# Rework of the small PE steps in the SSD branch (time steps, cumulative decay, group RMS) and of the channel-mean matmuls of the conformer LayerNorm

A Trainium2 kernel in Tile, reviewed for correctness before it was run.

## The reference

~~~python
import math
import jax, jax.numpy as jnp
from jax import lax
import numpy as np
D_MODEL = 1024
BATCH = 1
SEQ = 1024
DEPTH = 1
CONV_DIM = D_MODEL
CONV_KERNEL = 31
SSM_EXPAND = 2
SSM_DIM = SSM_EXPAND * D_MODEL
SSM_HEAD_DIM = 64
SSM_HEADS = SSM_DIM // SSM_HEAD_DIM
SSM_GROUPS = 4
SSM_STATE = 128
SSM_CONV = 4
SSM_CHUNK = 128
SSM_BC = 2 * SSM_GROUPS * SSM_STATE
FFN_DIM = 2816
FFN_CONV = 3
DN_ALPHA = (2 * DEPTH) ** 0.25
DN_BETA = (8 * DEPTH) ** -0.25
LN_EPS = 1e-5
RMS_EPS = 1e-5
IN_SIZES = (2 * CONV_DIM, SSM_DIM, SSM_DIM + SSM_BC, SSM_HEADS, D_MODEL, D_MODEL)
IN_DIM = sum(IN_SIZES)
kernel_name = "hybrid_conformer_ssd_deepnorm"
def layer_norm(x, g, b):
    xf = x.astype(jnp.float32)
    mu = jnp.mean(xf, axis=-1, keepdims=True)
    var = jnp.mean(jnp.square(xf - mu), axis=-1, keepdims=True)
    return ((xf - mu) * lax.rsqrt(var + LN_EPS) * g.astype(jnp.float32)
            + b.astype(jnp.float32)).astype(x.dtype)
def causal_dwconv(x, w, b):
    k = w.shape[0]
    y = lax.conv_general_dilated(
        x, w[:, None, :].astype(x.dtype), window_strides=(1,),
        padding=[(k - 1, 0)], dimension_numbers=("NWC", "WIO", "NWC"),
        feature_group_count=x.shape[-1])
    return y + b.astype(x.dtype)
def split_in(u):
    idx = [int(v) for v in np.cumsum(IN_SIZES)[:-1]]
    return jnp.split(u, idx, axis=-1)
def conformer_branch(u_glu, dw_w, dw_b, ln_g, ln_b, w_out):
    a, g = jnp.split(u_glu, 2, axis=-1)
    v = a * jax.nn.sigmoid(g)
    v = causal_dwconv(v, dw_w, dw_b)
    v = jax.nn.silu(layer_norm(v, ln_g, ln_b))
    return v @ w_out
def ssd_chunked(x, dt, a_head, bm, cm):
    b, t, h, p = x.shape
    g, n = bm.shape[2], bm.shape[3]
    r = h // g
    L = SSM_CHUNK
    c = t // L
    xs = (x * dt[..., None]).reshape(b, c, L, g, r, p)
    a = (dt * a_head).reshape(b, c, L, g, r).transpose(0, 1, 3, 4, 2)
    bc = bm.reshape(b, c, L, g, n)
    cc = cm.reshape(b, c, L, g, n)
    a_cs = jnp.cumsum(a, axis=-1)
    seg = a_cs[..., :, None] - a_cs[..., None, :]
    causal = jnp.tril(jnp.ones((L, L), dtype=bool))
    decay = jnp.where(causal, jnp.exp(jnp.where(causal, seg, 0.0)), 0.0)
    cb = jnp.einsum("bclgn,bcsgn->bcgls", cc, bc)
    y_diag = jnp.einsum("bcgrls,bcsgrp->bclgrp", cb[:, :, :, None] * decay, xs)
    decay_states = jnp.exp(a_cs[..., -1:] - a_cs)
    states = jnp.einsum("bclgn,bcgrl,bclgrp->bcgrpn", bc, decay_states, xs)
    chunk_decay = jnp.exp(a_cs[..., -1])
    def step(carry, inp):
        s_c, d_c = inp
        return d_c[..., None, None] * carry + s_c, carry
    init = jnp.zeros((b, g, r, p, n), states.dtype)
    _, prev = lax.scan(step, init, (jnp.moveaxis(states, 1, 0),
                                    jnp.moveaxis(chunk_decay, 1, 0)))
    prev = jnp.moveaxis(prev, 0, 1)
    y_off = jnp.einsum("bclgn,bcgrpn,bcgrl->bclgrp", cc, prev, jnp.exp(a_cs))
    return (y_diag + y_off).reshape(b, t, h, p)
def ssd_branch(z, xbc, dt_raw, conv_w, conv_b, dt_bias, a_log, d_skip, norm_w, w_out):
    bsz, t, _ = z.shape
    xbc = jax.nn.silu(causal_dwconv(xbc, conv_w, conv_b))
    gn = SSM_GROUPS * SSM_STATE
    xs = xbc[..., :SSM_DIM]
    bm = xbc[..., SSM_DIM:SSM_DIM + gn].reshape(bsz, t, SSM_GROUPS, SSM_STATE)
    cm = xbc[..., SSM_DIM + gn:].reshape(bsz, t, SSM_GROUPS, SSM_STATE)
    dt = jax.nn.softplus(dt_raw.astype(jnp.float32) + dt_bias.astype(jnp.float32))
    a_head = -jnp.exp(a_log.astype(jnp.float32))
    xh = xs.reshape(bsz, t, SSM_HEADS, SSM_HEAD_DIM).astype(jnp.float32)
    y = ssd_chunked(xh, dt, a_head, bm.astype(jnp.float32), cm.astype(jnp.float32))
    y = y + xh * d_skip.astype(jnp.float32)[:, None]
    yg = (y.reshape(bsz, t, SSM_DIM) * jax.nn.silu(z.astype(jnp.float32)))
    yg = yg.reshape(bsz, t, SSM_GROUPS, SSM_DIM // SSM_GROUPS)
    yg = yg * lax.rsqrt(jnp.mean(jnp.square(yg), axis=-1, keepdims=True) + RMS_EPS)
    yn = (yg.reshape(bsz, t, SSM_DIM) * norm_w.astype(jnp.float32)).astype(z.dtype)
    return yn @ w_out
def conv_ffn(h, w_up, dw_w, dw_b, w_down):
    u = causal_dwconv(h @ w_up, dw_w, dw_b)
    gate, val = jnp.split(u, 2, axis=-1)
    return (jax.nn.silu(gate) * val) @ w_down
def setup_inputs(seed: int = 0) -> dict:
    key = jax.random.key(seed)
    ks = jax.random.split(key, 32)
    f32 = jnp.float32
    nrm = lambda k, shape, s: (jax.random.normal(k, shape, f32) * s).astype(f32)
    gain = lambda k, shape: 1.0 + 0.05 * jax.random.normal(k, shape, f32)
    small = lambda k, shape: 0.02 * jax.random.normal(k, shape, f32)
    dt0 = jnp.exp(jax.random.uniform(ks[12], (DEPTH, SSM_HEADS), f32)
                  * (math.log(0.1) - math.log(0.001)) + math.log(0.001))
    return {
        "x": jax.random.normal(ks[0], (BATCH, SEQ, D_MODEL), f32),
        "ln_in_g": gain(ks[1], (D_MODEL,)),
        "ln_in_b": small(ks[2], (D_MODEL,)),
        "w_in": nrm(ks[3], (DEPTH, D_MODEL, IN_DIM), D_MODEL ** -0.5),
        "conv_dw_w": nrm(ks[4], (DEPTH, CONV_KERNEL, CONV_DIM), CONV_KERNEL ** -0.5),
        "conv_dw_b": small(ks[5], (DEPTH, CONV_DIM)),
        "conv_ln_g": gain(ks[6], (DEPTH, CONV_DIM)),
        "conv_ln_b": small(ks[7], (DEPTH, CONV_DIM)),
        "w_conv_out": nrm(ks[8], (DEPTH, CONV_DIM, D_MODEL), DN_BETA * CONV_DIM ** -0.5),
        "ssm_conv_w": nrm(ks[9], (DEPTH, SSM_CONV, SSM_DIM + SSM_BC), SSM_CONV ** -0.5),
        "ssm_conv_b": small(ks[10], (DEPTH, SSM_DIM + SSM_BC)),
        "ssm_dt_bias": dt0 + jnp.log(-jnp.expm1(-dt0)),
        "ssm_a_log": jnp.log(jax.random.uniform(ks[13], (DEPTH, SSM_HEADS), f32, 1.0, 16.0)),
        "ssm_d": gain(ks[14], (DEPTH, SSM_HEADS)),
        "ssm_norm_w": gain(ks[15], (DEPTH, SSM_DIM)),
        "w_ssm_out": nrm(ks[16], (DEPTH, SSM_DIM, D_MODEL), DN_BETA * SSM_DIM ** -0.5),
        "w_o": nrm(ks[17], (DEPTH, D_MODEL, D_MODEL), DN_BETA * D_MODEL ** -0.5),
        "ln1_g": gain(ks[18], (DEPTH, D_MODEL)),
        "ln1_b": small(ks[19], (DEPTH, D_MODEL)),
        "w_ffn_up": nrm(ks[20], (DEPTH, D_MODEL, 2 * FFN_DIM), DN_BETA * D_MODEL ** -0.5),
        "ffn_dw_w": nrm(ks[21], (DEPTH, FFN_CONV, 2 * FFN_DIM), FFN_CONV ** -0.5),
        "ffn_dw_b": small(ks[22], (DEPTH, 2 * FFN_DIM)),
        "w_ffn_down": nrm(ks[23], (DEPTH, FFN_DIM, D_MODEL), DN_BETA * FFN_DIM ** -0.5),
        "ln2_g": gain(ks[24], (DEPTH, D_MODEL)),
        "ln2_b": small(ks[25], (DEPTH, D_MODEL)),
    }
def reference(x, ln_in_g, ln_in_b, w_in, conv_dw_w, conv_dw_b, conv_ln_g, conv_ln_b,
              w_conv_out, ssm_conv_w, ssm_conv_b, ssm_dt_bias, ssm_a_log, ssm_d,
              ssm_norm_w, w_ssm_out, w_o, ln1_g, ln1_b, w_ffn_up, ffn_dw_w, ffn_dw_b,
              w_ffn_down, ln2_g, ln2_b):
    h = layer_norm(x, ln_in_g, ln_in_b)
    for l in range(DEPTH):
        u = h @ w_in[l]
        u_glu, z, xbc, dt_raw, gate_a, gate_b = split_in(u)
        y_a = conformer_branch(u_glu, conv_dw_w[l], conv_dw_b[l], conv_ln_g[l],
                               conv_ln_b[l], w_conv_out[l])
        y_b = ssd_branch(z, xbc, dt_raw, ssm_conv_w[l], ssm_conv_b[l], ssm_dt_bias[l],
                         ssm_a_log[l], ssm_d[l], ssm_norm_w[l], w_ssm_out[l])
        mix = (jax.nn.sigmoid(gate_a) * y_a + jax.nn.sigmoid(gate_b) * y_b) @ w_o[l]
        h = layer_norm(DN_ALPHA * h + mix, ln1_g[l], ln1_b[l])
        ffn = conv_ffn(h, w_ffn_up[l], ffn_dw_w[l], ffn_dw_b[l], w_ffn_down[l])
        h = layer_norm(DN_ALPHA * h + ffn, ln2_g[l], ln2_b[l])
    return h
_drawn_inputs = setup_inputs
def setup_inputs(seed=0):
    import zlib
    import numpy as np
    out = dict(_drawn_inputs(seed))
    spreads = {}
    factors = {'ln_in_b': 2.68,
     'conv_dw_b': 8.0,
     'conv_ln_g': 8.0,
     'conv_ln_b': 43.425,
     'ssm_conv_b': 8.0,
     'ssm_d': 8.0,
     'ssm_norm_w': 6.706,
     'ln1_b': 2.833,
     'ffn_dw_b': 8.0,
     'ln2_b': 2.812}
    for name, (base, spread) in spreads.items():
        noise = np.random.default_rng([zlib.crc32(name.encode()), seed]).standard_normal(out[name].shape)
        drawn = base * np.exp(spread * noise) if base else spread * noise
        out[name] = __import__('jax').numpy.asarray(drawn.astype(out[name].dtype))
    for name, factor in factors.items():
        out[name] = (out[name] * factor).astype(out[name].dtype)
    return out
~~~

## The kernel before

This version passed the check below.

Parts that the change does not touch are left out, as marked.

~~~python
from contextlib import ExitStack
import concourse.bass as bass
import concourse.tile as tile
from concourse import mybir
from concourse.masks import make_identity, make_lower_triangular, make_upper_triangular
from concourse._compat import with_exitstack
F32 = mybir.dt.float32
F32R = mybir.dt.float32r
AF = mybir.ActivationFunctionType
ALU = mybir.AluOpType
AX = mybir.AxisListType
PSUM = bass.MemoryType.PSUM
DRAM = bass.MemoryType.DRAM
P = 128
D = 1024
T = 1024
HALF = 512
KD = D // P
FF = 2816
NF = FF // P
KC = 31
LEAD = 8
HEADS = 32
GROUPS = 4
HP = 64
ALPHA = 2.0 ** 0.25
EPS = 1e-5
PC_DTB = 0
PC_CW = 1
PC_CB = PC_CW + 8 * KC
PC_LG = PC_CB + 8
PC_LB = PC_LG + 8
PC_SW = PC_LB + 8
PC_SB = PC_SW + 24 * 4
PC_FW = PC_SB + 24
PC_FB = PC_FW + 44 * 3
PC_N = PC_FB + 44
RW_ING, RW_INB, RW_1G, RW_1B, RW_2G, RW_2B = (i * D for i in range(6))
RW_AL = 6 * D
RW_N = RW_AL + HEADS
CT_A, CT_G, CT_X, CT_B, CT_C, CT_DT, CT_GA, CT_GB = 0, 8, 16, 32, 36, 40, 41, 49
CT_N = 57
# ... lines 43 to 57 left out
):
    nc = tc.nc
    V, A, G, TE, SY = nc.vector, nc.scalar, nc.gpsimd, nc.tensor, nc.sync
    def pool(name, bufs=1, **kw):
        return tc.tile_pool(name=name, bufs=bufs, reuse_waits="tile", **kw)
    const = ctx.enter_context(tc.tile_pool(name="const", bufs=1))
    big = ctx.enter_context(tc.tile_pool(name="big", bufs=2))
    wst = ctx.enter_context(tc.tile_pool(name="wst", bufs=3))
    wsp = ctx.enter_context(tc.tile_pool(name="wsp", bufs=3))
    dram = ctx.enter_context(tc.tile_pool(name="scr", bufs=1, space=DRAM))
    pacc = ctx.enter_context(tc.tile_pool(name="pacc", bufs=4, space=PSUM))
    psm = ctx.enter_context(tc.tile_pool(name="psm", bufs=4, space=PSUM))
    n_ps = [0]
    def bank(which):
        n_ps[0] += 1
        pl, tag = (pacc, "acc") if which else (psm, "sm")
        return pl.tile([P, 512], F32, tag=tag, name=f"{tag}{n_ps[0]}")
    ident = const.tile([P, P], F32, name="ident")
    make_identity(nc, ident)
    edge = ctx.enter_context(pool("edge", side="right"))
    edge.tile([P, 56], F32, name="edge")
    mean_stack = ExitStack()
    mean_w = mean_stack.enter_context(pool("mean", side="right")).tile([P, P], F32, name="mean_w")
    V.memset(mean_w, 1.0 / D)
    state_stack = ExitStack()
    statep = state_stack.enter_context(pool("states", side="right"))
    upper = statep.tile([P, P], F32, name="upper")
    make_upper_triangular(nc, upper, 1.0, diag=True)
    later = statep.tile([P, P], F32, name="later")
    make_lower_triangular(nc, later, 1.0, diag=False)
    ones = statep.tile([P, P], F32, name="ones")
    V.memset(ones, 1.0)
    eps = const.tile([P, 1], F32, name="eps")
    V.memset(eps, EPS)
    pc = const.tile([P, PC_N + 88], F32, name="pc")
    a_log = statep.tile([P, HEADS], F32, name="a_log")
    nskip = statep.tile([P, 2, 16], F32, name="nskip")
    pick = statep.tile([P, 4, 4], F32, name="pick")
    V.memset(pick, 0.0)
    for c in range(4):
        V.memset(pick[:, c, c : c + 1], 1.0)
    u_halo = statep.tile([P, 24, 3], F32, name="u_halo")
    G.memset(u_halo, 0.0)
    v_halo = statep.tile([P, 8, KC - 1], F32, name="v_halo")
    G.memset(v_halo, 0.0)
    fold = statep.tile([2 * HEADS, HEADS], F32, name="fold")
    V.tensor_add(fold, ident[: 2 * HEADS, :HEADS], ident[: 2 * HEADS, HEADS : 2 * HEADS])
    states = [statep.tile([P, HALF], F32, name=f"state{g}") for g in range(GROUPS)]
    dts = [statep.tile([P, 4, HEADS], F32, name=n) for n in ("dtv", "wds")]
    edc = statep.tile([P, 2, 4, HEADS], F32, name="edc")
    cums = statep.tile([P, 4, HEADS], F32, name="cums")
    h_scr = [dram.tile([HALF, D], F32, name=f"h_scr{i}") for i in range(2)]
    h1_scr = dram.tile([T, D], F32, name="h1_scr")
    first_scr = [dram.tile([2, P, HALF], F32, name=f"first_scr{j}") for j in range(LEAD)]
    NK = NF // 2
    b11_scr = [dram.tile([P, HALF], F32, name=f"b11_scr{k}") for k in range(NK)]
    b2_scr, t32_scr, t41_scr = (
        [dram.tile([P, T], F32, name=f"{n}_scr{k}") for k in range(NK)] for n in ("b2", "t32", "t41")
    )
    c_scr = [dram.tile([8, P, HALF], F32, name=f"c_scr{i}") for i in range(2)]
    g_scr = [dram.tile([8, P, HALF], F32, name=f"g_scr{i}") for i in range(2)]
    e_scr = [dram.tile([HEADS, HALF], F32, name=f"e_scr{i}") for i in range(2)]
    cum_scr = [dram.tile([GROUPS, 4, 8, P], F32, name=f"cum_scr{i}") for i in range(2)]
    r_scr = [dram.tile([GROUPS, HALF], F32, name=f"r_scr{i}") for i in range(2)]
    y_scr = [dram.tile([8, P, HALF], F32, name=f"y_scr{i}") for i in range(2)]
    def weights(src, name, pl=None, eng=None, bufs=None):
        with tc.high_priority(offset=4000):
            st = wst.tile([P, D], F32, tag="st", name=f"st_{name}")
            SY.dma_start(st, src)
            w = (pl or wsp).tile([P, 2, D], F32R, tag="w", bufs=bufs, name=f"w_{name}")
            A.copy(w[:, 0, :], st)
            (eng or V).tensor_tensor(
                out=w[:, 1, :], in0=st, in1=w[:, 0, :].bitcast(F32), op=ALU.subtract
            )
        return w
    def raw_weights(ct, name):
        st = wst.tile([P, D], F32, tag="st", name=f"st_{name}")
        SY.dma_start(st, wcol[ct])
        return st
    def split_weights(st, name):
        w = wsp.tile([P, 2, D], F32R, tag="w", name=f"w_{name}")
        A.copy(w[:, 0, :], st)
        V.tensor_tensor(
            out=w[:, 1, :], in0=st, in1=w[:, 0, :].bitcast(F32), op=ALU.subtract
        )
        return w
    def weights_side_by_side(st, name):
        w = wsp.tile([P, 2, D], F32R, tag="w", name=f"w_{name}")
        sv = st.rearrange("p (k c) -> p k c", k=KD)[:, :, :HEADS]
        wv = w[:, 0, : KD * 2 * HEADS].rearrange("p (k c) -> p k c", k=KD)
        hi, lo = wv[:, :, :HEADS], wv[:, :, HEADS:]
        A.copy(hi, sv)
        V.tensor_tensor(out=lo, in0=sv, in1=hi.bitcast(F32), op=ALU.subtract)
        return wv
    def big_tile(name):
        return big.tile([P, 2, KD, HALF], F32R, tag="big", name=name)
    def mm3(ps, wa, xa, start, stop, more=False):
        TE.matmul(ps, wa(0), xa(0), start=start, stop=False, skip_group_check=more)
        TE.matmul(ps, wa(0), xa(1), start=False, stop=False, skip_group_check=more)
        TE.matmul(ps, wa(1), xa(0), start=False, stop=stop, skip_group_check=more)
    def project(ps, w, xs):
        for k in range(KD):
# ... lines 160 to 165 left out
            )
    def split_to(dst, j, src):
        A.copy(dst[:, 0, j, :], src)
        V.tensor_tensor(
            out=dst[:, 1, j, :], in0=src, in1=dst[:, 0, j, :].bitcast(F32), op=ALU.subtract
        )
    def transposed(src, q):
        pt = bank(0)
        for i in range(4):
            TE.transpose(
                pt[:, i * P : (i + 1) * P], src[:, (q + i) * P : (q + i + 1) * P], ident
            )
        return pt.rearrange("p (k t) -> p k t", k=4)
    def transpose_to(dst, src, t, k0, n):
        for q in range(0, n, 4):
            pv = transposed(src, q)
            hi = dst[:, 0, k0 + q : k0 + q + 4, t * P : (t + 1) * P]
            lo = dst[:, 1, k0 + q : k0 + q + 4, t * P : (t + 1) * P]
            A.copy(hi, pv)
            V.tensor_tensor(out=lo, in0=pv, in1=hi.bitcast(F32), op=ALU.subtract)
    def row(pl, start, n, name, tag=None):
        r = pl.tile([P, n], F32, tag=tag or name, name=name)
        SY.dma_start(r, prow[start : start + n].partition_broadcast(P))
        return r
    def ln_part(pl, t, st, q):
        V.bn_stats(out=st[:, q, :], in_=t[:, q * 512 : (q + 1) * 512])
    def ln_stats(pl, tiles, name, sts=None):
        n = len(tiles)
        mv = pl.tile([P, n, 2], F32, tag="ln_mv", bufs=2, name=f"mv_{name}")
        rs = pl.tile([P, n], F32, tag="ln_rs", bufs=2, name=f"rs_{name}")
        for i, t in enumerate(tiles):
            if sts:
                st = sts[i]
            else:
                st = pl.tile([P, 2, 6], F32, tag="ln_st", bufs=2, name=f"st_{name}{i}")
                for q in range(2):
                    ln_part(pl, t, st, q)
            V.bn_aggr(out=mv[:, i, :], in_=st)
        A.activation(out=rs, in_=mv[:, :, 1], func=AF.Sqrt, bias=eps)
        V.reciprocal(out=rs, in_=rs)
        return mv, rs
    def ln_apply(t, mv, rs, i, g, b, op=ALU.subtract):
        V.scalar_tensor_tensor(
            out=t, in0=t, scalar=mv[:, i, 0:1], in1=g, op0=op, op1=ALU.mult
# ... lines 210 to 213 left out
    def ln_first():
        hT = big_tile("hT0")
        et = mybir.EngineType
        with pool("lnin0", side="right") as pl:
# ... lines 218 to 220 left out
            ):
                A.activation(out=pl.tile([P, 1], F32, name="warm"), in_=eps, func=AF.Sqrt)
                for t in range(4):
                    xt = pl.tile([P, D], F32, tag="x", bufs=4, name=f"x0_{t}")
# ... lines 225 to 230 left out
                SY.dma_start(pc[:, :PC_N], pcol[:, :PC_N])
                SY.dma_start(a_log, prow[RW_AL : RW_AL + HEADS].partition_broadcast(P))
                SY.dma_start(nskip.rearrange("p i k -> p (i k)"), pcol[:, PC_N:])
                mvs = [pl.tile([P, 1, 2], F32, name=f"mv_in{t}") for t in range(4)]
                rss = [pl.tile([P, 1], F32, name=f"rs_in{t}") for t in range(4)]
                work = pl.tile([P, D], F32, name="ln_work")
                pts = {}
                def stats(t):
                    st = pl.tile([P, 2, 6], F32, name=f"st_in{t}")
                    for q in range(2):
                        ln_part(pl, xts[t], st, q)
                    V.bn_aggr(out=mvs[t][:, 0, :], in_=st)
                    A.activation(out=rss[t], in_=mvs[t][:, :, 1], func=AF.Sqrt, bias=eps)
                def sums(t):
                    mean, var = mvs[t][:, 0, 0:1], mvs[t][:, 0, 1:2]
                    A.activation(out=work, in_=xts[t], func=AF.Identity, accum_out=var)
                    A.mul(mean, var, -1.0 / D)
                    A.activation(out=work, in_=xts[t], func=AF.Square, bias=mean, accum_out=var)
                    A.activation(out=rss[t], in_=var, func=AF.Sqrt, bias=eps, scale=1.0 / D)
                def norm(*ts):
                    for t in ts:
                        V.reciprocal(out=rss[t], in_=rss[t])
                        V.scalar_tensor_tensor(
                            out=xts[t], in0=xts[t], scalar=mvs[t][:, 0, 0:1], in1=gb[0],
                            op0=ALU.subtract if t < 2 else ALU.add, op1=ALU.mult,
                        )
                    for t in ts:
# ... lines 258 to 264 left out
                def hi(t):
                    pts[t] = [transposed(xts[t], q) for q in (0, 4)]
                    for q, pt in zip((0, 4), pts[t]):
                        A.copy(hT[:, 0, q : q + 4, t * P : (t + 1) * P], pt)
                def lo(t):
                    for q, pt in zip((0, 4), pts[t]):
                        ks, ts = slice(q, q + 4), slice(t * P, (t + 1) * P)
                        V.tensor_tensor(
                            out=hT[:, 1, ks, ts], in0=pt, in1=hT[:, 0, ks, ts].bitcast(F32),
                            op=ALU.subtract,
                        )
                pss = [bank(1) for _ in range(3)]
                ws = []
                def columns(i, q, parts):
                    ts = slice(q * 256, (q + 1) * 256)
                    n = len(parts)
                    for m, (a, b) in enumerate(parts):
                        for k in range(KD):
                            if i:
                                w, ps = ws[i][:, a, k * P : (k + 1) * P], pss[i][:, ts]
                            else:
                                w, ps = ws[0][:, k, :], pss[0][: 2 * HEADS, ts]
                            TE.matmul(
                                ps,
                                w,
# ... lines 290 to 317 left out
    def ln_in():
        hT = big_tile("hT1")
        with pool("lnin1", side="right") as pl:
            xts = []
            with tc.high_priority(offset=6000):
                for t in range(4):
                    xt = pl.tile([P, D], F32, tag="x", bufs=4, name=f"x1_{t}")
# ... lines 325 to 333 left out
    def time_steps(pl, hh, ps):
        n2 = 2 * HEADS
        dtc = pl.tile([n2, HALF], F32, tag="yo", bufs=2, name=f"dtc{hh}")
        A.activation(
            out=dtc, in_=ps[:n2, :], func=AF.Identity, bias=pc[:n2, PC_DTB : PC_DTB + 1]
        )
        pt = bank(0)
        for c in range(4):
            TE.matmul(
                pt[:, c * HEADS : (c + 1) * HEADS],
                dtc[:, c * P : (c + 1) * P],
                fold,
                start=True,
                stop=True,
            )
        n = 4 * HEADS
        dtv, wds = (d.rearrange("p c h -> p (c h)") for d in dts)
        work = pl.tile([P, 8 * P], F32, tag="m", bufs=2, name=f"sp{hh}")
        v, s, s2, q, a = (work[:, i * n : (i + 1) * n] for i in range(5))
        ea = work[:, 5 * n : 6 * n + HEADS]
        e = ea[:, :n]
        V.tensor_scalar_mul(ea[:, n:], a_log, -1.0)
        V.tensor_copy(v, pt[:, :n])
        A.activation(out=e, in_=v, func=AF.Abs)
        A.activation(out=ea, in_=ea, func=AF.Exp, scale=-1.0)
        V.tensor_scalar_add(s, e, 2.0)
        V.reciprocal(out=s, in_=s)
# ... lines 361 to 379 left out
        )
        pa = bank(0)
        for c in range(4):
            TE.matmul(
                pa[:HEADS, c * P : (c + 1) * P],
                a[:, c * HEADS : (c + 1) * HEADS],
                upper,
                start=True,
                stop=True,
            )
        eh = pl.tile([HEADS, HALF], F32, tag="yo", bufs=2, name=f"sp_eh{hh}")
        cum = pl.tile([HEADS, HALF], F32, tag="xsd", name=f"sp_cum{hh}")
        A.activation(out=eh, in_=pa[:HEADS], func=AF.Exp)
        V.tensor_copy(cum, pa[:HEADS])
        for g in range(GROUPS):
            G.dma_start(
                cum_scr[hh][g].rearrange("c h l -> h c l"),
                cum[8 * g : 8 * g + 8].rearrange("h (c l) -> h c l", c=4),
            )
        G.dma_start(e_scr[hh], eh)
        pc_t = bank(0)
        for c in range(4):
            TE.matmul(
                pc_t[:, c * HEADS : (c + 1) * HEADS],
                cum[:, c * P : (c + 1) * P],
                ident[:HEADS, :HEADS],
                start=True,
                stop=True,
            )
        V.tensor_copy(cums.rearrange("p c h -> p (c h)"), pc_t[:, :n])
        pe = bank(0)
        for i, m in enumerate((later, ones)):
            TE.matmul(pe[:, i * n : (i + 1) * n], m, a, start=True, stop=True)
        ev = edc.rearrange("p i c h -> p (i c h)")
        A.activation(out=ev, in_=pe[:, : 2 * n], func=AF.Exp)
        V.tensor_mul(wds, dtv, edc[:, 0].rearrange("p c h -> p (c h)"))
    def column(hh, hT, ct):
# ... lines 417 to 419 left out
    def first_columns(hT):
# ... lines 421 to 424 left out
        for j in range(2):
            for k in range(KD):
                TE.matmul(
                    pss[0][: 2 * HEADS],
                    wd[:, k, :],
# ... lines 430 to 436 left out
    def conv4(pl, hh, ps, j):
        u = pl.tile([P, HALF + 3], F32, tag="u", bufs=3, name=f"u{hh}_{j}")
        o = pl.tile([P, HALF], F32, tag="xbc", bufs=12, name=f"xbc{hh}_{j}")
        wc = PC_SW + j * 4
        A.copy(u[:, 3:], ps)
        A.copy(u[:, :3], u_halo[:, j, :])
        A.activation(out=o, in_=ps, func=AF.Identity, scale=pc[:, wc + 3 : wc + 4])
        for k in range(3):
            V.scalar_tensor_tensor(
# ... lines 446 to 452 left out
        if hh == 0:
            A.copy(u_halo[:, j, :], u[:, HALF : HALF + 3])
        A.activation(out=o, in_=o, func=AF.Silu, bias=pc[:, PC_SB + j : PC_SB + j + 1])
        return o
    def glu(pl, hh, hT, i):
        pa, pg = bank(1), bank(1)
        wa = weights(wcol[CT_A + i], f"ga{hh}_{i}")
        project(pa, wa, hT)
        wg = weights(wcol[CT_G + i], f"gg{hh}_{i}")
        project(pg, wg, hT)
        v = pl.tile([P, HALF + KC - 1], F32, tag="v", bufs=4, name=f"v{hh}_{i}")
        s = pl.tile([P, HALF], F32, tag="sig", name=f"sig{hh}_{i}")
        A.activation(out=s, in_=pg, func=AF.Sigmoid)
        A.copy(v[:, : KC - 1], v_halo[:, i, :])
        V.tensor_mul(v[:, KC - 1 :], pa, s)
        if hh == 0:
            A.copy(v_halo[:, i, :], v[:, HALF:])
        return v
    def conv31(pl, hh, vs):
        accs = {}
        for i, v in vs:
            wc = PC_CW + i * KC
            c = pl.tile([P, HALF], F32, tag="c", bufs=2, name=f"c{hh}_{i}")
            A.activation(
                out=c,
                in_=v[:, KC - 1 :],
                func=AF.Identity,
                scale=pc[:, wc + KC - 1 : wc + KC],
                bias=pc[:, PC_CB + i : PC_CB + i + 1],
            )
            accs[i] = c
# ... lines 484 to 496 left out
    def z_gate(pl, hh, hT, g):
        zs = []
        for i in range(0, 4, 2):
# ... lines 500 to 502 left out
            for k, ps in enumerate(pss):
                z = pl.tile([P, HALF], F32, tag="zs", bufs=5, name=f"zs{hh}_{g}_{i + k}")
                A.activation(out=z, in_=ps, func=AF.Silu)
                zs.append(z)
        return zs
    def ssd_group(pl, hh, g, xT, BT, CT, gate):
        S = states[g]
        h8 = slice(8 * g, 8 * g + 8)
        acc = pl.tile([P, 4, HALF], F32, tag="ys", name=f"ys{hh}_{g}")
        ev = e_scr[hh].rearrange("(g i j) t -> g j i t", j=2, i=4)
        for j in range(2):
            G.dma_start(acc[j * HP : (j + 1) * HP], ev[g, j].partition_broadcast(HP))
        def heads(t):
            return t.rearrange("p (h q) -> p h q", h=8)
# ... lines 517 to 520 left out
        for c in range(4):
            nm = f"{hh}_{g}_{c}"
            cs = slice(c * P, (c + 1) * P)
            first = hh == 0 and c == 0
            last = hh == 1 and c == 3
            px = bank(0)
            for i in range(4):
                TE.transpose(px[:, i * P : (i + 1) * P], xT[i][:, cs], ident)
            pb = bank(0)
            if not last:
                TE.transpose(pb[:, :P], BT[:, cs], ident)
                bt = pl.tile([P, P], F32, tag="bt", name=f"bt{nm}")
                A.copy(bt, pb[:, :P])
            TE.matmul(pb[:, P : 2 * P], BT[:, cs], CT[:, cs], start=True, stop=True)
            m = pl.tile([P, 8, P], F32, tag="m", bufs=2, name=f"m{nm}")
            mf = m.rearrange("p h l -> p (h l)")
            G.dma_start(
                mf, cum_scr[hh][g, c].rearrange("h l -> (h l)").partition_broadcast(P)
            )
            for h in range(8):
                k = 8 * g + h
                A.activation(
                    out=m[:, h, :], in_=m[:, h, :], func=AF.Relu, scale=-1.0,
                    bias=cums[:, c, k : k + 1],
                )
            A.activation(out=mf, in_=mf, func=AF.Exp, scale=-1.0)
            cbm = pl.tile([P, P], F32, tag="cbm", name=f"cbm{nm}")
            V.tensor_mul(cbm, pb[:, P : 2 * P], upper)
            xs = pl.tile([P, HALF], F32, tag="xs", name=f"xs{nm}")
            V.tensor_tensor(
                out=heads(xs), in0=heads(px), in1=per_head(dts[0][:, c, h8]), op=ALU.mult
            )
            if not last:
                xsd = pl.tile([P, HALF], F32, tag="xsd", name=f"xsd{nm}")
                for h in range(8):
                    hs, k = slice(h * HP, (h + 1) * HP), 8 * g + h
                    A.mul(xsd[:, hs], px[:, hs], dts[1][:, c, k : k + 1])
            V.tensor_tensor(out=m, in0=m, in1=cbm.unsqueeze(1).to_broadcast([P, 8, P]), op=ALU.mult)
            if not first:
                po = bank(0)
                for i in range(4):
                    ts = slice(i * P, (i + 1) * P)
                    TE.matmul(po[:, ts], S[:, ts], CT[:, cs], start=True, stop=True)
                V.tensor_tensor(out=acc[:, :, cs], in0=by_tile(po), in1=acc[:, :, cs], op=ALU.mult)
            if not last:
                pn = bank(0)
                TE.matmul(pn, bt, xsd, start=True, stop=True)
                if first:
                    V.tensor_copy(S, pn)
                else:
                    V.tensor_tensor(
                        out=heads(S), in0=heads(S), in1=per_head(edc[:, 1, c, h8]), op=ALU.mult
                    )
                    V.tensor_add(S, S, pn)
            py = bank(0)
            for h in range(8):
                TE.matmul(
                    py[h % 2 * HP : (h % 2 + 1) * HP, h // 2 * P : (h // 2 + 1) * P],
                    xs[:, h * HP : (h + 1) * HP],
                    m[:, h, :],
                    start=True,
                    stop=True,
                )
            if first:
                A.copy(acc[:, :, cs], by_tile(py))
            else:
                V.tensor_tensor(out=acc[:, :, cs], in0=acc[:, :, cs], in1=by_tile(py), op=ALU.add)
        zs = gate()
        ss = pl.tile([P, HALF], F32, tag="ss", name=f"ss{hh}_{g}")
        for i, y in enumerate(xT):
# ... lines 591 to 596 left out
            if i == 0:
                A.activation(out=ss, in_=y, func=AF.Square)
            else:
                sq = pl.tile([P, HALF], F32, tag="yo", bufs=2, name=f"sq{hh}_{g}_{i}")
                A.activation(out=sq, in_=y, func=AF.Square)
                V.tensor_add(ss, ss, sq)
        def normed(yT):
            pm = bank(0)
            for c in range(4):
                TE.matmul(
                    pm[:4, :P], pick[:, c, :], ss[:, c * P : (c + 1) * P],
                    start=c == 0, stop=c == 3,
                )
            r = pl.tile([4, P], F32, tag="rr", name=f"rr{hh}_{g}")
            A.activation(out=r, in_=pm[:4, :P], func=AF.Sqrt, bias=eps[:4], scale=1.0 / HALF)
            V.reciprocal(out=r, in_=r)
            rd = r_scr[hh][g]
            G.dma_start(rd.rearrange("(c t) -> c t", c=4), r)
            G.dma_start(ss, rd.partition_broadcast(P))
            for i, y in enumerate(xT):
                k = 4 * g + i
                V.scalar_tensor_tensor(
                    out=y, in0=y, scalar=nskip[:, 0, k : k + 1], in1=ss,
                    op0=ALU.mult, op1=ALU.mult,
                )
                split_to(yT, (g % 2) * 4 + i, y)
        return normed
    def ssm_out_first(pl, hh, yT):
        for j in range(8):
# ... lines 626 to 628 left out
            y = pl.tile([P, HALF], F32, tag="ya", bufs=2, name=f"ya{hh}_{j}")
            A.copy(y, ps)
            SY.dma_start(y_scr[hh][j], y)
    def mixers(hh, hT, pre):
        pre = pre or first_columns(hT)
        with pool(f"mixers{hh}") as pl:
            time_steps(pl, hh, pre[0])
            for g in range(GROUPS):
                BT = conv4(pl, hh, column(hh, hT, CT_B + g) if g else pre[1], 16 + g)
                CT = conv4(pl, hh, column(hh, hT, CT_C + g) if g else pre[2], 20 + g)
# ... lines 639 to 647 left out
                vs = [(i, glu(pl, hh, hT, i)) for i in (2 * g, 2 * g + 1)]
                done = ssd_group(pl, hh, g, xT, BT, CT, lambda: z_gate(pl, hh, hT, g))
                with tc.high_priority(offset=-1500):
                    conv31(pl, hh, vs)
            for j in range(8):
                pg = bank(1)
                project(pg, weights(wcol[CT_GA + j], f"gt{hh}_{j}"), hT)
                ga = pl.tile([P, HALF], F32, tag="ya", bufs=2, name=f"gt{hh}_{j}")
                A.activation(out=ga, in_=pg, func=AF.Sigmoid)
                SY.dma_start(g_scr[hh][j], ga)
                if j == 1:
                    done(yT)
        return yT
    def combine(hh, hT, yT):
        with pool(f"comb{hh}") as pl:
            mb, gates = [], {}
            def gate(j):
                pg = bank(1)
                project(pg, weights(wcol[CT_GB + j], f"gb{hh}_{j}"), hT)
                gb = pl.tile([P, HALF], F32, tag="gate", bufs=3, name=f"gb{hh}_{j}")
                A.activation(out=gb, in_=pg, func=AF.Sigmoid)
                gates[j] = gb
            gate(0)
            gate(1)
            for j in range(8):
# ... lines 673 to 675 left out
                ya = pl.tile([P, HALF], F32, tag="yb", bufs=2, name=f"yb{hh}_{j}")
# ... lines 677 to 679 left out
                m = pl.tile([P, HALF], F32, tag=f"mb{j}", name=f"mb{hh}_{j}")
# ... lines 681 to 683 left out
            with tc.high_priority(offset=300):
                cs = []
                for i in range(8):
                    c = pl.tile([P, HALF], F32, tag=f"c{i}", name=f"cc{hh}_{i}")
                    SY.dma_start(c, c_scr[hh][i])
                    cs.append(c)
                def temp(name, bufs=1):
                    return pl.tile([P, HALF], F32, tag=name, bufs=bufs, name=f"{name}_{hh}")
                mean = temp("mean")
                G.tensor_add(mean, cs[0], cs[1])
                for c in cs[2:]:
                    G.tensor_add(mean, mean, c)
                pm = bank(0)
                TE.matmul(pm, mean_w, mean, start=True, stop=True)
                var = temp("var")
                for i, c in enumerate(cs):
                    V.tensor_tensor(out=c, in0=c, in1=pm, op=ALU.subtract)
                    if i == 0:
                        A.activation(out=var, in_=c, func=AF.Square)
                    else:
                        sq = pl.tile([P, HALF], F32, tag="sq", bufs=2, name=f"csq{hh}_{i}")
                        A.activation(out=sq, in_=c, func=AF.Square)
                        G.tensor_add(var, var, sq)
                pv = bank(0)
                TE.matmul(pv, mean_w, var, start=True, stop=True)
                A.activation(out=var, in_=pv, func=AF.Sqrt, bias=eps)
                V.reciprocal(out=var, in_=var)
                sT = pl.tile([P, 2, KD, HALF], F32R, tag="sT", name=f"sT{hh}")
                for i, c in enumerate(cs):
                    V.tensor_mul(c, c, var)
                    A.activation(
                        out=c,
                        in_=c,
                        func=AF.Silu,
                        scale=pc[:, PC_LG + i : PC_LG + i + 1],
                        bias=pc[:, PC_LB + i : PC_LB + i + 1],
                    )
                    split_to(sT, i, c)
            mixT = big_tile(f"mixT{hh}")
            for j in range(8):
                ga = pl.tile([P, HALF], F32, tag="gate", bufs=3, name=f"gl{hh}_{j}")
# ... lines 725 to 731 left out
    def out_proj(pl, rs, hh, mixT):
# ... lines 733 to 736 left out
        sts = [pl.tile([P, 2, 6], F32, name=f"st_o{hh}_{t}") for t in range(4)]
# ... lines 738 to 787 left out
    def product(ps, w, xs, first):
        for k in range(4):
            mm3(
# ... lines 791 to 794 left out
                k == 3,
                not first,
            )
    def split_pair(pl, src, name, n=D, bufs=None, tag="w"):
        w = pl.tile([P, 2, n], F32R, tag=tag, bufs=bufs, name=f"w_{name}")
        A.copy(w[:, 0, :], src)
        V.tensor_tensor(out=w[:, 1, :], in0=src, in1=w[:, 0, :].bitcast(F32), op=ALU.subtract)
        return w
    def ffn_blocks(tp, qp, mixT):
        g, b = row(tp, RW_1G, D, "ln1_g"), row(tp, RW_1B, D, "ln1_b")
        rows = [tp.tile([P, D], F32, tag="row", bufs=3, name=f"r{t}") for t in range(4)]
        for t in range(4):
            SY.dma_start(rows[t], h1_scr[t * P : (t + 1) * P, :])
        def by_channels(r):
            pv = []
            for q in range(2):
                pt = bank(0)
                for i in range(4):
                    c = (4 * q + i) * P
                    TE.transpose(pt[:, i * P : (i + 1) * P], r[:, c : c + P], ident)
                pv.append(pt.rearrange("p (k t) -> p k t", k=4))
            return pv
        def parts(dst, src):
            A.copy(dst(0), src)
            V.tensor_tensor(out=dst(1), in0=src, in1=dst(0).bitcast(F32), op=ALU.subtract)
        b1 = big_tile("h1b1")
        raw = tp.tile([P, KD, HALF], F32, name="h1raw")
        for t in range(4):
            ts = slice(t * P, (t + 1) * P)
            for q, pv in enumerate(by_channels(rows[t])):
                ks = slice(4 * q, 4 * q + 4)
                parts(lambda i: b1[:, i, ks, ts], pv)
                A.copy(raw[:, ks, ts], pv)
        sums = [qp.tile([P, 2, 4, HALF], F32R, name=f"h1s{i}") for i in (1, 2, 3)]
        rest = [tp.tile([P, D], F32, tag="row", bufs=3, name=f"r{4 + t}") for t in range(4)]
        b2, kept = [], []
        def block_sums(t):
            SY.dma_start(h1_scr[HALF + t * P : HALF + (t + 1) * P, :], rest[t])
            e = V if t == 3 else G
            ts = slice(t * P, (t + 1) * P)
            b12, b22 = by_channels(rest[t])
            t0, t1, t2 = (
                tp.tile([P, 4, P], F32, tag=f"ts{i}", bufs=n, name=f"ts{i}_{t}")
                for i, n in ((0, 2), (1, 1), (2, 2))
            )
            A.copy(t0, b12)
            e.tensor_tensor(out=t1, in0=raw[:, 0:4, ts], in1=t0, op=ALU.subtract)
            V.tensor_tensor(out=t0, in0=t0, in1=b22, op=ALU.subtract)
            parts(lambda i: sums[0][:, i, :, ts], b22)
            V.tensor_tensor(out=t2, in0=t0, in1=raw[:, 0:4, ts], op=ALU.subtract)
            parts(lambda i: sums[2][:, i, :, ts], t2)
            parts(lambda i: sums[1][:, i, :, ts], t1)
            e.tensor_tensor(out=t2, in0=raw[:, 4:8, ts], in1=t2, op=ALU.add)
            kept.append((ts, t0, t2))
            if t >= 2:
                if not b2:
                    b2.append(big_tile("h1b2"))
                for ks, t3, t4 in kept:
                    parts(lambda i: b2[0][:, i, 0:4, ks], t3)
                    parts(lambda i: b2[0][:, i, 4:8, ks], t4)
                kept.clear()
        out_proj_pairs(tp, rest, mixT, g, b, block_sums)
# ... lines 857 to 865 left out
    def up_first(upp, fp, bl, j):
# ... lines 867 to 869 left out
        else:
            with tc.high_priority(offset=4000):
                st = wst.tile([P, D], F32, tag="st", name=f"st_ue{j}")
                SY.dma_start(st, wup[2 * j])
                w = [upp.tile([P, D], F32R, tag="o", bufs=3, name=f"ue{i}_{j}") for i in range(2)]
                A.copy(w[0], st)
                V.tensor_tensor(out=w[1], in0=st, in1=w[0].bitcast(F32), op=ALU.subtract)
        ps = bank(1)
        for q, block in enumerate(("b11", "b21")):
            product(ps, lambda i: w[i][:, q * HALF : (q + 1) * HALF], bl[block], q == 0)
            f = fp.tile([P, HALF], F32, tag="first", bufs=2, name=f"first{q}_{j}")
            A.copy(f, ps)
            A.dma_start(first_scr[j][q], f)
    def up_weights(upp, j):
        with tc.high_priority(offset=2000):
            r1 = wst.tile([P, D], F32, tag="st", name=f"ra{j}")
            SY.dma_start(r1, wup[2 * j])
            if j:
                r2 = upp.tile([P, D], F32, tag="raw", bufs=3, name=f"rb{j}")
            else:
                r2 = wst.tile([P, D], F32, tag="st", name=f"rb{j}")
# ... lines 891 to 893 left out
            s3 = upp.tile([P, HALF], F32, tag="s3", name=f"s3_{j}")
# ... lines 895 to 902 left out
    def up_pair(upp, us, bl, j, kept, ws):
        ue, w24, w10, w3 = ws or up_weights(upp, j)
        ug, uv = us[2 * j % 4], us[(2 * j + 1) % 4]
        s = upp.tile([P, HALF], F32, tag="s", bufs=3, name=f"s{j}")
# ... lines 907 to 942 left out
        for jj, u in ((j, ug), (NF + j, uv)):
            o = upp.tile([P, T], F32, tag="o", bufs=3, name=f"fo{jj}")
# ... lines 945 to 981 left out
    def down(upp, dp):
        LAST, EARLY = 8, 5
        X, Y = [bank(1) for _ in range(4)], [bank(0) for _ in range(4)]
# ... lines 985 to 988 left out
        c4 = [dp.tile([P, HALF], F32, name=f"c4_{k}") for k in range(NK - 1)]
        c4.append(upp.tile([P, HALF], F32, tag="s3", name="c4_last"))
        rs = [rows[:, t * D : (t + 1) * D] for t in range(8)]
        sts = [dp.tile([P, 2, 6], F32, name=f"st_f{t}") for t in range(8)]
        E, L = slice(0, HALF), slice(HALF, D)
        gb = []
        def load_rows(p, w):
# ... lines 996 to 1002 left out
            if p == 2:
                dp.tile([P, 32], F32, name="down_pad")
                for n, start in (("g", RW_2G), ("b", RW_2B)):
                    r = upp.tile([P, D], F32, tag="o", bufs=3, name=f"ln2_{n}")
# ... lines 1007 to 1011 left out
        def raw(name):
# ... lines 1013 to 1015 left out
            return pl.tile([P, D], F32, tag=tag, bufs=3, name=f"{name}_{n_raw}")
        last = []
        def load(p, k):
# ... lines 1019 to 1029 left out
            with tc.high_priority(offset=4000):
# ... lines 1031 to 1065 left out
                else:
                    own = n_steps % 2 and n_steps > 2
                    w = (dp if own else wsp).tile(
# ... lines 1069 to 1080 left out
        def block(ps, w, t, first, k):
# ... lines 1082 to 1088 left out
            )
        def own(ps, r, cs, op):
            V.scalar_tensor_tensor(out=r[:, cs], in0=r[:, cs], scalar=ALPHA, in1=ps, op0=ALU.mult, op1=op)
        def more(ps, r, cs, op):
            V.tensor_tensor(out=r[:, cs], in0=r[:, cs], in1=ps, op=op)
        def one(t):
# ... lines 1095 to 1146 left out
    with pool("rows0") as pl:
        rs = [pl.tile([P, D], F32, name=f"r0_{t}") for t in range(4)]
# ... lines 1149 to 1160 left out
    us = [upp.tile([P, T + 32], F32, name=f"u{i}") for i in range(3)]
# ... lines 1162 to 1169 left out
    us.append(up.tile([P, T + 2], F32, name="u3"))
# ... lines 1171 to 1186 left out
_OUT = "out_0_dram"
# ... lines 1188 to 1253 left out
def kernel(**inputs):
# ... lines 1255 to 1258 left out
    args = [
        nc.dram_tensor(k, v.shape, mybir.dt.from_np(v.dtype), kind="ExternalInput").ap()
        for k, v in arrays.items()
    ]
    args.append(nc.dram_tensor(_OUT, (T, D), F32, kind="ExternalOutput").ap())
# ... lines 1264 to 1268 left out
~~~

## The change

The change makes the small tensor-engine steps cheaper. Identity and `fold` matmuls become transposes. The cumulative sums and the RMS sums go to four 32-partition column tiles of one bank, so that the following ScalarE and VectorE steps and the `cum_scr` store run on 128 partitions at once. The LayerNorm means use a float32r weight of 1/1024 against a high and low split of the data in place of a plain fp32 matmul. `state_pad` is as large as the removed `pick` and `fold` together, so the `states` pool keeps its size.

~~~diff
--- before.py
+++ after.py
@@ -76,33 +76,28 @@
     make_identity(nc, ident)
     edge = ctx.enter_context(pool("edge", side="right"))
     edge.tile([P, 56], F32, name="edge")
     mean_stack = ExitStack()
-    mean_w = mean_stack.enter_context(pool("mean", side="right")).tile([P, P], F32, name="mean_w")
-    V.memset(mean_w, 1.0 / D)
+    mean_w = mean_stack.enter_context(pool("mean", side="right")).tile([P, P], F32R, name="mean_w")
     state_stack = ExitStack()
     statep = state_stack.enter_context(pool("states", side="right"))
     upper = statep.tile([P, P], F32, name="upper")
     make_upper_triangular(nc, upper, 1.0, diag=True)
     later = statep.tile([P, P], F32, name="later")
     make_lower_triangular(nc, later, 1.0, diag=False)
     ones = statep.tile([P, P], F32, name="ones")
     V.memset(ones, 1.0)
+    V.tensor_scalar_mul(mean_w, ones, 1.0 / D)
     eps = const.tile([P, 1], F32, name="eps")
     V.memset(eps, EPS)
     pc = const.tile([P, PC_N + 88], F32, name="pc")
+    statep.tile([P, 48], F32, name="state_pad")
     a_log = statep.tile([P, HEADS], F32, name="a_log")
     nskip = statep.tile([P, 2, 16], F32, name="nskip")
-    pick = statep.tile([P, 4, 4], F32, name="pick")
-    V.memset(pick, 0.0)
-    for c in range(4):
-        V.memset(pick[:, c, c : c + 1], 1.0)
     u_halo = statep.tile([P, 24, 3], F32, name="u_halo")
     G.memset(u_halo, 0.0)
     v_halo = statep.tile([P, 8, KC - 1], F32, name="v_halo")
     G.memset(v_halo, 0.0)
-    fold = statep.tile([2 * HEADS, HEADS], F32, name="fold")
-    V.tensor_add(fold, ident[: 2 * HEADS, :HEADS], ident[: 2 * HEADS, HEADS : 2 * HEADS])
     states = [statep.tile([P, HALF], F32, name=f"state{g}") for g in range(GROUPS)]
     dts = [statep.tile([P, 4, HEADS], F32, name=n) for n in ("dtv", "wds")]
     edc = statep.tile([P, 2, 4, HEADS], F32, name="edc")
     cums = statep.tile([P, 4, HEADS], F32, name="cums")
@@ -116,9 +111,9 @@
     )
     c_scr = [dram.tile([8, P, HALF], F32, name=f"c_scr{i}") for i in range(2)]
     g_scr = [dram.tile([8, P, HALF], F32, name=f"g_scr{i}") for i in range(2)]
     e_scr = [dram.tile([HEADS, HALF], F32, name=f"e_scr{i}") for i in range(2)]
-    cum_scr = [dram.tile([GROUPS, 4, 8, P], F32, name=f"cum_scr{i}") for i in range(2)]
+    cum_scr = [dram.tile([4, HEADS, P], F32, name=f"cum_scr{i}") for i in range(2)]
     r_scr = [dram.tile([GROUPS, HALF], F32, name=f"r_scr{i}") for i in range(2)]
     y_scr = [dram.tile([8, P, HALF], F32, name=f"y_scr{i}") for i in range(2)]
     def weights(src, name, pl=None, eng=None, bufs=None):
         with tc.high_priority(offset=4000):
@@ -338,23 +333,20 @@
             out=dtc, in_=ps[:n2, :], func=AF.Identity, bias=pc[:n2, PC_DTB : PC_DTB + 1]
         )
         pt = bank(0)
         for c in range(4):
-            TE.matmul(
-                pt[:, c * HEADS : (c + 1) * HEADS],
-                dtc[:, c * P : (c + 1) * P],
-                fold,
-                start=True,
-                stop=True,
-            )
+            TE.transpose(pt[:, c * n2 : (c + 1) * n2], dtc[:, c * P : (c + 1) * P], ident[:n2, :n2])
         n = 4 * HEADS
         dtv, wds = (d.rearrange("p c h -> p (c h)") for d in dts)
         work = pl.tile([P, 8 * P], F32, tag="m", bufs=2, name=f"sp{hh}")
         v, s, s2, q, a = (work[:, i * n : (i + 1) * n] for i in range(5))
         ea = work[:, 5 * n : 6 * n + HEADS]
         e = ea[:, :n]
         V.tensor_scalar_mul(ea[:, n:], a_log, -1.0)
-        V.tensor_copy(v, pt[:, :n])
+        pv = pt[:, : 2 * n].rearrange("p (c i h) -> p c i h", c=4, i=2)
+        vv = v.rearrange("p (c h) -> p c h", c=4)
+        V.tensor_copy(vv, pv[:, :, 0, :])
+        V.tensor_tensor(out=vv, in0=vv, in1=pv[:, :, 1, :], op=ALU.add)
         A.activation(out=e, in_=v, func=AF.Abs)
         A.activation(out=ea, in_=ea, func=AF.Exp, scale=-1.0)
         V.tensor_scalar_add(s, e, 2.0)
         V.reciprocal(out=s, in_=s)
@@ -379,34 +371,19 @@
             op1=ALU.mult,
         )
         pa = bank(0)
         for c in range(4):
-            TE.matmul(
-                pa[:HEADS, c * P : (c + 1) * P],
-                a[:, c * HEADS : (c + 1) * HEADS],
-                upper,
-                start=True,
-                stop=True,
-            )
-        eh = pl.tile([HEADS, HALF], F32, tag="yo", bufs=2, name=f"sp_eh{hh}")
-        cum = pl.tile([HEADS, HALF], F32, tag="xsd", name=f"sp_cum{hh}")
-        A.activation(out=eh, in_=pa[:HEADS], func=AF.Exp)
-        V.tensor_copy(cum, pa[:HEADS])
-        for g in range(GROUPS):
-            G.dma_start(
-                cum_scr[hh][g].rearrange("c h l -> h c l"),
-                cum[8 * g : 8 * g + 8].rearrange("h (c l) -> h c l", c=4),
-            )
-        G.dma_start(e_scr[hh], eh)
+            hs = slice(c * HEADS, (c + 1) * HEADS)
+            TE.matmul(pa[hs, :P], a[:, hs], upper, start=True, stop=True)
+        eh = pl.tile([P, HALF], F32, tag="yo", bufs=2, name=f"sp_eh{hh}")[:, :P]
+        cum = pl.tile([P, HALF], F32, tag="xsd", name=f"sp_cum{hh}")[:, :P]
+        A.activation(out=eh, in_=pa[:, :P], func=AF.Exp)
+        V.tensor_copy(cum, pa[:, :P])
+        G.dma_start(cum_scr[hh].rearrange("c h l -> (c h) l"), cum)
+        for c in range(4):
+            G.dma_start(e_scr[hh][:, c * P : (c + 1) * P], eh[c * HEADS : (c + 1) * HEADS])
         pc_t = bank(0)
-        for c in range(4):
-            TE.matmul(
-                pc_t[:, c * HEADS : (c + 1) * HEADS],
-                cum[:, c * P : (c + 1) * P],
-                ident[:HEADS, :HEADS],
-                start=True,
-                stop=True,
-            )
+        TE.transpose(pc_t[:, :P], cum, ident)
         V.tensor_copy(cums.rearrange("p c h -> p (c h)"), pc_t[:, :n])
         pe = bank(0)
         for i, m in enumerate((later, ones)):
             TE.matmul(pe[:, i * n : (i + 1) * n], m, a, start=True, stop=True)
@@ -528,15 +505,16 @@
                 TE.transpose(px[:, i * P : (i + 1) * P], xT[i][:, cs], ident)
             pb = bank(0)
             if not last:
                 TE.transpose(pb[:, :P], BT[:, cs], ident)
+            TE.matmul(pb[:, P : 2 * P], BT[:, cs], CT[:, cs], start=True, stop=True)
+            if not last:
                 bt = pl.tile([P, P], F32, tag="bt", name=f"bt{nm}")
                 A.copy(bt, pb[:, :P])
-            TE.matmul(pb[:, P : 2 * P], BT[:, cs], CT[:, cs], start=True, stop=True)
             m = pl.tile([P, 8, P], F32, tag="m", bufs=2, name=f"m{nm}")
             mf = m.rearrange("p h l -> p (h l)")
             G.dma_start(
-                mf, cum_scr[hh][g, c].rearrange("h l -> (h l)").partition_broadcast(P)
+                mf, cum_scr[hh][c, h8].rearrange("h l -> (h l)").partition_broadcast(P)
             )
             for h in range(8):
                 k = 8 * g + h
                 A.activation(
@@ -603,16 +581,19 @@
         def normed(yT):
             pm = bank(0)
             for c in range(4):
                 TE.matmul(
-                    pm[:4, :P], pick[:, c, :], ss[:, c * P : (c + 1) * P],
-                    start=c == 0, stop=c == 3,
+                    pm[c * HEADS : (c + 1) * HEADS, :P],
+                    ones[:, :HEADS],
+                    ss[:, c * P : (c + 1) * P],
+                    start=True,
+                    stop=True,
                 )
-            r = pl.tile([4, P], F32, tag="rr", name=f"rr{hh}_{g}")
-            A.activation(out=r, in_=pm[:4, :P], func=AF.Sqrt, bias=eps[:4], scale=1.0 / HALF)
+            r = pl.tile([P, P], F32, tag="rr", name=f"rr{hh}_{g}")
+            A.activation(out=r, in_=pm[:, :P], func=AF.Sqrt, bias=eps, scale=1.0 / HALF)
             V.reciprocal(out=r, in_=r)
             rd = r_scr[hh][g]
-            G.dma_start(rd.rearrange("(c t) -> c t", c=4), r)
+            G.dma_start(rd.rearrange("(c t) -> c t", c=4), r[::HEADS, :])
             G.dma_start(ss, rd.partition_broadcast(P))
             for i, y in enumerate(xT):
                 k = 4 * g + i
                 V.scalar_tensor_tensor(
@@ -688,14 +669,23 @@
                     SY.dma_start(c, c_scr[hh][i])
                     cs.append(c)
                 def temp(name, bufs=1):
                     return pl.tile([P, HALF], F32, tag=name, bufs=bufs, name=f"{name}_{hh}")
+                def averaged(src, name):
+                    parts = pl.tile([P, 2, HALF], F32R, tag="avg", name=f"avg{name}_{hh}")
+                    A.copy(parts[:, 0], src)
+                    V.tensor_tensor(
+                        out=parts[:, 1], in0=src, in1=parts[:, 0].bitcast(F32), op=ALU.subtract
+                    )
+                    ps = bank(0)
+                    for i in range(2):
+                        TE.matmul(ps, mean_w, parts[:, i], start=i == 0, stop=i == 1)
+                    return ps
                 mean = temp("mean")
                 G.tensor_add(mean, cs[0], cs[1])
                 for c in cs[2:]:
                     G.tensor_add(mean, mean, c)
-                pm = bank(0)
-                TE.matmul(pm, mean_w, mean, start=True, stop=True)
+                pm = averaged(mean, "m")
                 var = temp("var")
                 for i, c in enumerate(cs):
                     V.tensor_tensor(out=c, in0=c, in1=pm, op=ALU.subtract)
                     if i == 0:
@@ -703,10 +693,9 @@
                     else:
                         sq = pl.tile([P, HALF], F32, tag="sq", bufs=2, name=f"csq{hh}_{i}")
                         A.activation(out=sq, in_=c, func=AF.Square)
                         G.tensor_add(var, var, sq)
-                pv = bank(0)
-                TE.matmul(pv, mean_w, var, start=True, stop=True)
+                pv = averaged(var, "v")
                 A.activation(out=var, in_=pv, func=AF.Sqrt, bias=eps)
                 V.reciprocal(out=var, in_=var)
                 sT = pl.tile([P, 2, KD, HALF], F32R, tag="sT", name=f"sT{hh}")
                 for i, c in enumerate(cs):
~~~

## The check

The check is the build for the chip, then a run in the instruction-level simulator with its race detector on. The run must end, and the outputs must be finite and agree with the reference within bounds. The ways it can end:

A. it passes
B. a data race: two accesses to the same memory (SBUF, PSUM or DRAM) that nothing orders, a PSUM bank conflict among them
C. a semaphore race: a wait that different increments can meet, or an increment or clear that is not ordered with a wait and can change what the wait sees
D. deadlock or hang: instructions wait on each other for ever, whether the build finds the cycle, the simulator stops, or the run times out
E. NaN or inf turns up in an output or on the way
F. wrong values: finite, but they differ from the reference by more than the check allows
G. a read of memory that was never written or still holds another tile's data, or an access out of bounds
H. the build refuses the kernel: no space, an operand or instruction that the hardware rules do not allow, or a check of the builder such as low-precision accumulation
I. the chip stops the program with an error

## The review, before the run

**Time steps.** `dtc` is [64, 512]. Each `TE.transpose(pt[:, c * n2 : (c + 1) * n2], ..., ident[:n2, :n2])` gives [128, 64], and four of them fill columns 0–255 of the bank. The view `(c i h)` with c=4, i=2 gives h=32. Index i=0 holds the high rows and i=1 the low rows, which is the sum that `fold` made. The add has one PSUM input (`in1=pv[:, :, 1, :]`), so it breaks no VectorE operand rule.

**Cumulative sums.** `TE.matmul(pa[hs, :P], a[:, hs], upper, ...)` writes partitions 32c to 32c+31. The four together cover all 128, so `pa[:, :P]` is fully written before Exp and the copy read it. Each is its own start/stop group in its own quadrant. The Trainium skill's PSUM page puts the flag clearing at bank times quadrant, so no group disturbs another. Row (c h) of `cum` matches `cum_scr[hh].rearrange("c h l -> (c h) l")`. The reader `cum_scr[hh][c, h8]` takes eight contiguous rows, 1024 values, which fits `mf`. One 128×128 transpose gives `pc_t[l, c*32+h]`, the layout of `cums`.

**e_scr.** Four DMAs write disjoint column blocks, [32, 128] each. The broadcast read overlaps all four, and Tile orders accesses to DRAM tiles, as it already did for the four partial writes of the old `cum_scr`.

**Slots.** `eh` and `cum` keep 2048 bytes per partition under tags `yo` and `xsd`. `rr` stays at 512 bytes.

**pb.** The B·C matmul now precedes `A.copy(bt, pb[:, :P])`. It starts a group in the same bank, but a start clears bits, not data, and the columns are disjoint. The transposed block survives. Tile orders PE, ScalarE and VectorE on that bank.

**Group RMS.** `ones[:, :HEADS]` makes 32 equal rows per chunk, so all 128 rows of `pm[:, :P]` are written. `r[::HEADS, :]` takes rows 0, 32, 64 and 96, matching the [4, 128] view of `rd`. `ones` lives in `statep`, as `pick` did, so its lifetime is enough.

**LayerNorm means.** `mean_w` is written after `ones` by an instruction with a float32r output. 1/1024 is a power of two and therefore exact. The high and low parts keep nearly fp32 accuracy. Both operands are float32r, and start and stop fall on i=0 and i=1. `avg` has one slot. Its second use needs `var`, which already depends on the first product, so no circular wait arises.

**Space.** `avg` adds 4096 bytes to `comb`. Visible tags were 83,968 bytes, so the sum is 88,064. The mixers pool's visible tags come to about 88,068 bytes. With `big` 65,536, `wst` 12,288, `wsp` 24,576, constants about 3,100 and the right side about 14,700, the total is about 208,300 of about 212,800. The first combine, with the states alive, therefore needs no more than the mixers, which already fit. `state_pad` is 192 bytes, equal to `pick` plus `fold`. The unwritten `edge` tile is a precedent for an unwritten pad.

**Doubtful places.** The first is a matmul output starting at partition 96. Earlier visible code used only 0 and 64. The skill's TensorE page allows 0/32/64/96 and reports a 4×4 packing measured on the chip. With K=128 and M=32, the tile (0, 96) is legal.

The second, and the place that deserves least trust, is the DMA source with a partition step of 32. Compute operands may not do that. The skill's DMA page says a DMA takes its partition from dim 0 only, and here the step is in dim 0, with rows contiguous. No stated rule forbids it. If it fails, the builder refuses it or the wrong rows reach `r_scr`.

**Races and semaphores.** Nothing is hand-synchronised. All accesses go through tiles.

Chances: A 79%, B 2%, C 1%, D 2%, E 1%, F 3%, G 2%, H 9%, I 1%.

Forecast: A

## The result

The version passed the check. It also gave the right result on a Trainium2 chip.

## Which parts matter

Each of these was run through the same check:

- the change without its part at lines 383 to 534 (from `TE.matmul(`) of the kernel before: was refused by the build ("ValueError: Input dims and shape must have the same length. input_dims = [["c"], ["h"], ["l"]], input_shape = [32, 128] /   line 1268, in kernel: kernel_body(tc, *args) /   line 1147, in kernel_body: yT = mixers(0, hT, pre)")
- the change without its part at lines 692 to 708 (from `mean = temp("mean")`) of the kernel before: was refused by the build ("AssertionError: matmul: lhsT has dtype dt.float32r and rhs dt.float32; when either input is float32 or float32r both must have the same dtype (the compiler back end fails NEFF generation with NCC_IBIR034 "Mixing of 32-bit and non-32-bit Matmult inputs not supported"); tensor_copy one operand into a tile of the other's dtype /   line 1246, in kernel: kernel_body(tc, *args) /   line 1126, in kernel_body: mixT = combine(0, hT, yT)")

## Why

**Cumulative sums.** `TE.matmul(pa[hs, :P], a[:, hs], upper, start=True, stop=True)` gives chunk c the partitions 32c to 32c+31. Four chunks of 32 heads cover all 128, so Exp and the copy over `pa[:, :P]` read only written rows. Each matmul stays in its own quadrant, and flag clearing goes by bank and quadrant, so no start disturbs another chunk.

The rows now run (c, h). The write `cum_scr[hh].rearrange("c h l -> (c h) l")`, the read `cum_scr[hh][c, h8]` and the transpose into `cums` all use that order. The run without the part at lines 383 to 534 kept the old rearrange over `cum_scr[hh][g]`, now [32, 128], and the build refused it. So the tile's declaration and its users had to change together. A wrong order with matching dimensions would have given wrong values instead (not run).

**Time steps.** The old matmul with `fold` added rows h and h+32 of `dtc`. The transposes put these in columns (c, i, h), and the code copies `pv[:, :, 0, :]`, then adds `pv[:, :, 1, :]`. Each instruction takes only one tensor input from PSUM. Swapping the order to (i, c, h) would have mixed chunks with halves (not run).

**Group RMS.** `ones[:, :HEADS]` makes 32 equal rows per chunk, so the Sqrt over `pm[:, :P]` finds every row written. A single column of ones would have left 124 rows unwritten under the same Sqrt (not run). `r[::HEADS, :]` then takes rows 0, 32, 64 and 96. Its partition step is in dim 0 and it is a DMA operand. The right result on the chip shows that this access reads each chunk's rows in the intended order; since the 32 rows of a chunk are equal, it does not show which row of each block is read.

**The pb bank.** The B·C matmul now comes before `A.copy(bt, pb[:, :P])`. It writes columns 128–255, and its start clears flags, not the transposed data in columns 0–127. Tile orders the PE write and the ScalarE read of that bank.

**Channel means.** `mean_w` is float32r, and both parts of `averaged` are float32r. The run without the new averaging left an fp32 moving operand, and the build refused the dtype mix. The weight 1/1024 is a power of two, and the low part carries what the first copy rounds away, up to its own rounding to float32r. Passing only the high part would have built but dropped that remainder (not run).

`avg` has one slot. In code order the holder is `averaged(mean, "m")`, whose two matmuls read it. The waiter is `averaged(var, "v")`, further down. The holder's matmuls need nothing from the waiter, so this slot makes no cycle.

**Space.** `state_pad` is 192 bytes, the 64 of `pick` plus the 128 of `fold`. The build found room for the new `avg` of 4096 bytes.

**What the evidence does not settle.** The two left-out runs show only that a dtype pair and a layout must agree. Neither tests ordering or accuracy. No run isolates the time steps, the RMS change or `state_pad`, and no error margin or time is shown.

## On a chip

The chip run is reported as right, so for these inputs the strided DMA source, the matmul output at partition 96 and the float32r split also hold there. What stays open is whether every ordering holds on every run, and nothing shown says how many runs were made.

## The review in hindsight

The forecast was right. The deciding steps were following the (c, h) order through writer, reader and transpose ("Row (c h) of `cum` matches"), and checking that the 32-row blocks fill every partition read later. "Both operands are float32r" closed the dtype question that the second left-out run shows to be a hard refusal.

Two steps were looser than they read. "The high and low parts keep nearly fp32 accuracy" is asserted: no shown line or page gives the width of float32r. The stronger ground was that `split_to` already used the same split in a version that passed.

The space argument sets 88,064 bytes for the combine against about 88,068 for the mixers. A gap of four bytes, counted from visible tags without padding, cannot carry the word "therefore". The build settled it.

The strided DMA source was a fair place to doubt. The rule that a DMA takes its partition from dim 0 was the right one to apply, and it held.

## What to carry to other kernels

When the layout of a scratch tile changes, follow the index order through its declaration, every writer and every reader; the build catches a wrong number of dimensions in a `rearrange`, as one run above shows. When a matmul operand becomes float32r, the other operand must become float32r in the same change, or the build refuses it. When small outputs are spread over the four quadrants of a bank so that one instruction can read 128 partitions, count that every row it reads is written.
